# A change to a kernel

A Trainium2 kernel in raw Bass. Each change is traced through the code before it is run; then its result is given, and at the end why.

## The inputs

From the reference program:

~~~python
D_MODEL = 1024
BATCH = 1
SEQ = 2048
DEPTH = 1
HEAD_DIM = 64
N_Q_HEADS = 16
N_KV_HEADS = 4
GROUP = N_Q_HEADS // N_KV_HEADS
ATTN_WIDTH = N_Q_HEADS * HEAD_DIM
KV_WIDTH = N_KV_HEADS * HEAD_DIM
WINDOW = 128
BLOCK = 128
ROT_DIM = HEAD_DIM // 4
ROPE_THETA = 500000.0
NEG_INF = -1e30
LRU_WIDTH = 1024
LRU_BLOCKS = 16
LRU_BLOCK_W = LRU_WIDTH // LRU_BLOCKS
CONV_W = 4
LRU_C = 8.0
MIX_WIDTH = ATTN_WIDTH + LRU_WIDTH
IN_DIM = ATTN_WIDTH + 2 * KV_WIDTH + ATTN_WIDTH + 2 * LRU_WIDTH
SPLITS = tuple(np.cumsum([ATTN_WIDTH, KV_WIDTH, KV_WIDTH, ATTN_WIDTH, LRU_WIDTH]).tolist())
EPS = 1e-6
kernel_name = "hymba_swa_sink_rglru_hybrid"
_drawn_inputs = setup_inputs
def setup_inputs(seed: int = 0) -> dict:
    key = jax.random.key(seed)
    ks = jax.random.split(key, 16)
    f32 = jnp.float32
    x = jax.random.normal(ks[0], (BATCH, SEQ, D_MODEL), f32)
    ln_gain = 1.0 + 0.02 * jax.random.normal(ks[1], (DEPTH, D_MODEL), f32)
    w_in = jax.random.normal(ks[2], (DEPTH, D_MODEL, IN_DIM), f32) * D_MODEL ** -0.5
    sinks = 0.5 * jax.random.normal(ks[3], (DEPTH, N_Q_HEADS), f32)
    conv_w = jax.random.normal(ks[4], (DEPTH, CONV_W, LRU_WIDTH), f32) * CONV_W ** -0.5
    conv_b = 0.02 * jax.random.normal(ks[5], (DEPTH, LRU_WIDTH), f32)
    w_rgate = jax.random.normal(ks[6], (DEPTH, LRU_BLOCKS, LRU_BLOCK_W, LRU_BLOCK_W), f32) * LRU_BLOCK_W ** -0.5
    b_rgate = 0.02 * jax.random.normal(ks[7], (DEPTH, LRU_WIDTH), f32)
    w_igate = jax.random.normal(ks[8], (DEPTH, LRU_BLOCKS, LRU_BLOCK_W, LRU_BLOCK_W), f32) * LRU_BLOCK_W ** -0.5
    b_igate = 0.02 * jax.random.normal(ks[9], (DEPTH, LRU_WIDTH), f32)
    a0 = jax.random.uniform(ks[10], (DEPTH, LRU_WIDTH), f32, 0.9, 0.999)
    sig = a0 ** (1.0 / LRU_C)
    lru_lambda = jnp.log(sig) - jnp.log1p(-sig)
    attn_out_gain = 1.0 + 0.02 * jax.random.normal(ks[11], (DEPTH, ATTN_WIDTH), f32)
    lru_out_gain = 1.0 + 0.02 * jax.random.normal(ks[12], (DEPTH, LRU_WIDTH), f32)
    w_out = jax.random.normal(ks[13], (DEPTH, MIX_WIDTH, D_MODEL), f32) * MIX_WIDTH ** -0.5
    final_gain = 1.0 + 0.02 * jax.random.normal(ks[14], (D_MODEL,), f32)
    return {"x": x, "ln_gain": ln_gain, "w_in": w_in, "sinks": sinks,
            "conv_w": conv_w, "conv_b": conv_b, "w_rgate": w_rgate, "b_rgate": b_rgate,
            "w_igate": w_igate, "b_igate": b_igate, "lru_lambda": lru_lambda,
            "attn_out_gain": attn_out_gain, "lru_out_gain": lru_out_gain,
            "w_out": w_out, "final_gain": final_gain}
def setup_inputs(seed=0):
    import zlib
    import numpy as np
    out = dict(_drawn_inputs(seed))
    spreads = {}
    factors = {'sinks': 8.0,
     'b_rgate': 8.0,
     'b_igate': 8.0,
     'attn_out_gain': 5.649,
     'lru_out_gain': 5.897,
     'final_gain': 2.871}
    for name, (base, spread) in spreads.items():
        noise = np.random.default_rng([zlib.crc32(name.encode()), seed]).standard_normal(out[name].shape)
        drawn = base * np.exp(spread * noise) if base else spread * noise
        out[name] = __import__('jax').numpy.asarray(drawn.astype(out[name].dtype))
    for name, factor in factors.items():
        out[name] = (out[name] * factor).astype(out[name].dtype)
    return out
~~~

## The kernel

This version passes the check below. Parts that the changes do not touch are left out, as marked.

~~~python
from contextlib import ExitStack
import numpy as np
import concourse.bass as bass
from concourse import mybir
F32 = mybir.dt.float32
F32R = mybir.dt.float32r
BF16 = mybir.dt.bfloat16
U8 = mybir.dt.uint8
ALU = mybir.AluOpType
ACT = mybir.ActivationFunctionType
AXX = mybir.AxisListType.X
P = 128
SEQ, D = 2048, 1024
KC = D // P
HD = 64
KV, GQ = 4, 4
BLK = 128
ROT = HD // 4
T = 512
NBLK = T // BLK
NQUART = SEQ // T
NITER = NQUART * KV
LRU_W = 1024
UNITS = LRU_W // P // KV
BW = 64
EPS = 1e-6
MIX = 2048
EC = MIX // P
NTOK = SEQ // P
CONV = 4
BIG = 3.0e38
# ... lines 32 to 41 left out
NR = 16
# ... lines 43 to 49 left out
NPRM = 14
# ... lines 51 to 53 left out
class Signal:
    def __init__(self, ctx, nc, name, per, unit=1, lead=1, ahead=0):
        self.sem = ctx.enter_context(nc.semaphore(name))
# ... lines 57 to 59 left out
    def at(self, n, k):
        return self.sem, n * (self.per * self.unit) + (self.lead * self.per + k) * self.unit
    def one(self):
        self.count += 1
        return self.sem, self.unit
    def two(self):
        self.count += 2
        return self.sem, 2 * self.unit
    def three(self):
        self.count += 3
        return self.sem, 3 * self.unit
# ... lines 71 to 73 left out
class OutProjection:
    def __init__(self, nc, both, b, w_out, y_dram):
        self.nc, self.both, self.b, self.w_out, self.y_dram = nc, both, b, w_out, y_dram
        blocks = lambda ap: ap.rearrange("p s d -> p (s d)").rearrange("p (e t) -> p e t", e=EC)
        self.y_raw = [blocks(both.rows[:, :, :]), blocks(both.rope[:, :, :])]
# ... lines 79 to 82 left out
    def wo(self, e, low):
        if e >= EC // 2:
            return self.rest[:, e - EC // 2, low, :]
        return self.first[:, e // 4, low, e % 4, :]
    def load_w(self, sp, e):
        if e >= WSLOTS:
            sp.wait_ge(*self.b.wo_low.at(e - WSLOTS, 1))
        sp.dma_start(self.both.w_raw[:, e % WSLOTS, :], self.w_out[0, e * P:(e + 1) * P, :]
                     ).then_inc(*self.b.wo_in[e % WSLOTS].one())
    def load_y(self, sp, m, s):
        sp.wait_ge(*self.b.y_low.at(m, 2 * s - 2))
        sp.sem_inc(self.b.settled, 1)
        sp.wait_ge(*self.b.y_sq.at(m, 2 * s - 2))
        sp.sem_inc(self.b.settled, 1)
        sp.dma_start(self.y_raw[s], self.y_dram[:, :, bass.ds(m * (2 * P) + s * P, P)].rearrange("e p t -> p e t")
                     ).then_inc(*self.b.y_in[s].one())
    def high_w(self, act, e):
        s = e % WSLOTS
        act.wait_ge(*self.b.wo_in[s].at(e // WSLOTS, 1))
        self.nc.scalar.activation(self.wo(e, 0), self.both.w_raw[:, s, :], ACT.Copy,
                                  scale=self.both.egain[:, e:e + 1]).then_inc(*self.b.wo_high.one())
# ... lines 104 to 116 left out
    def high_y_group(self, act, m, s, g):
        part = slice(g * (EC // 2), (g + 1) * (EC // 2))
# ... lines 119 to 122 left out
    def low_y_group(self, dve, m, s, g):
        part = slice(g * (EC // 2), (g + 1) * (EC // 2))
# ... lines 125 to 128 left out
    def square_y(self, act, m, s, g):
        act.wait_ge(*self.b.y_part.at(m, 2 * s + g))
        act.wait_ge(*self.b.y_in[s].at(m, 1))
        self.nc.scalar.activation(self.both.sqy[:, :, :], self.y_raw[s][:, g * (EC // 2):(g + 1) * (EC // 2), :],
                                  ACT.Square).then_inc(*self.b.y_sq.one())
    def sum_y(self, dve, m, s, g):
# ... lines 135 to 137 left out
        for i, half in enumerate((4, 2, 1)):
# ... lines 139 to 143 left out
            ins = self.nc.vector.tensor_tensor(to, sqy[:, 0:half, :], sqy[:, half:2 * half, :], ALU.add)
            ins.then_inc(*(self.b.y_part if half == 1 else self.b.y_tree).one())
    def multiply(self, pe, banks, s, e, halves):
        g = e // (EC // 2)
        for j, (y, low) in enumerate(((self.y_hi, 0), (self.y_hi, 1), (self.y_lo, 0))):
            for h in halves:
                last = self.nc.tensor.matmul(banks[:, ACC[s, g][h], :], y[s][:, e, :],
                                             self.wo(e, low)[:, h * (D // 2):(h + 1) * (D // 2)],
                                             start=(e % (EC // 2) == 0 and j == 0),
                                             stop=(e % (EC // 2) == EC // 2 - 1 and j == 2))
        return last
    def chunk(self, pe, banks, s, e):
        last = self.multiply(pe, banks, s, e, range(2))
        if (e + 1) % (EC // 2) == 0:
            last.then_inc(*self.b.product[s].one())
def hymba_kernel(nc, x, ln_gain, w_tiles, sinks, w_gates, w_out, final_gain, channel_params, out_gains,
                 rope_cos, rope_sin, first_cap, out):
    y_dram = nc.dram_tensor("y_scratch", (EC, P, SEQ), F32, kind="Internal").ap()
    ws_dram = nc.dram_tensor("w_split_scratch", (KV, NG, 2, P, D), F32, kind="Internal").ap()
    with ExitStack() as top:
        def sb(name, shape, dt=F32):
            return top.enter_context(nc.sbuf_tensor(name, shape, dt))
        both = Record()
        both.ident = sb("ident", [P, P])
        both.ones = sb("ones", [P, 1])
        both.egain = sb("egain", [P, EC])
        both.w_raw = sb("w_raw", [P, WSLOTS, D])
        both.w_hi = sb("w_hi", [P, WSLOTS, D], F32R)
        both.w_lo = sb("w_lo", [P, WSLOTS, D], F32R)
        both.rows = sb("rows", [P, 2, D])
        both.split = sb("split", [P, 2, 2, KC * T], F32R)
        both.sqy = sb("sqy", [P, EC // 2, P])
        both.part = sb("part", [P, 2, P])
        both.ring = top.enter_context(nc.psum_tensor("ring", [P, RING, T], F32))
        both.rope = sb("rope", [P, 4, T])
        both.y_own = sb("y_own", [P, 2, EC, P], F32R)
        signals_b = signals_of_phase_b(nc, top)
        proj = OutProjection(nc, both, signals_b, w_out, y_dram)
# ... lines 182 to 185 left out
def phase_a(nc, top, block, both, signals_b, proj, x, ln_gain, w_tiles, sinks, w_gates,
# ... lines 187 to 192 left out
    h_hi = both.split[:, :, 0, :].rearrange("p q (k t) -> p q k t", k=KC)
    h_lo = both.split[:, :, 1, :].rearrange("p q (k t) -> p q k t", k=KC)
    with ExitStack() as ctx:
        signals = []
        def sb(name, shape, dt=F32):
            return ctx.enter_context(nc.sbuf_tensor(name, shape, dt))
        def sem(name):
            return top.enter_context(nc.semaphore(name))
        def signal(name, per, unit=1, ahead=0):
# ... lines 202 to 256 stand in the diff
        ps_t, ps_v = (ps_tv[:, i, :].rearrange("p (h t) -> p h t", h=GQ) for i in range(2))
        ps_second = ps_tv[:, :, :].rearrange("p i (h c) -> p (i h) c", h=2)
        scores_of = lambda b: ps_second if b == 1 else ps_s
        consts_in = sem("consts_in")
        zeroed = sem("zeroed")
        prm_step = sem("prm_step")
        prm_act = sem("prm_act")
        pro_x_in = [sem(f"pro_x_in{b}") for b in range(NBLK)]
        ident_made = sem("ident_made")
        prm_in = sem("prm_in")
        gain_in = sem("gain_in")
        x_early_root = sem("x_early_root")
        pro_sq, pro_ms, pro_root, pro_rs, pro_norm, pro_T, pro_hi, pro_lo = (
            sem("pro_" + s) for s in ("sq", "ms", "root", "rs", "norm", "T", "hi", "lo"))
        masks = sem("masks")
        table_in = sem("table_in")
        settled = sem("settled")
# ... lines 274 to 280 left out
        ring_ready = signal("ring_ready", NR, ahead=4)
# ... lines 282 to 307 left out
        scores = signal("scores", NBLK)
        s_cur = signal("s_cur", NBLK)
        s_sel = signal("s_sel", NBLK)
        s_cap = signal("s_cap", 1)
        s_sink = signal("s_sink", 2)
        s_stat = signal("s_stat", NBLK)
        p_exp = signal("p_exp", NBLK * GQ)
        p_den = signal("p_den", NBLK)
        p_norm = signal("p_norm", NBLK)
        p_T = signal("p_T", NBLK)
        p_high = signal("p_high", NBLK)
        p_low = signal("p_low", NBLK)
        p_cur = signal("p_cur", 2 * NBLK)
        pv = signal("pv", NBLK)
        o_lowdone = signal("o_lowdone", NBLK)
        o_sum = signal("o_sum", 2 * NBLK)
        ga_tanh = signal("ga_tanh", 2)
        ya_done = signal("ya_done", NBLK)
        ya_stored = Signal(top, nc, "ya_stored", 1, 16, lead=0)
        ya_out = signal("ya_out", 1)
# ... lines 328 to 338 left out
        one_minus = signal("one_minus", UNITS)
        root = signal("root", UNITS)
        i_x = signal("i_x", UNITS)
        scan_in = signal("scan_in", UNITS)
        scanned = signal("scanned", UNITS)
        h_kept = signal("h_kept", UNITS)
        gl_tanh = signal("gl_tanh", UNITS)
        yl_done = signal("yl_done", UNITS)
        yl_stored = Signal(top, nc, "yl_stored", UNITS, 16, lead=0)
        yl_out = [signal(f"yl_out{u}", 1) for u in range(UNITS)]
        bank = lambda r: ring[:, r % RING, :]
        f = lambda ap: ap.bitcast(F32)
        pro_x = [xb, ya[:, :, :].rearrange("p j t -> p (j t)"),
                 s_sb[:, :, :, :].rearrange("p s h t -> p (s h t)")[:, 0:D],
                 ri_all[:, :, :].rearrange("p u t -> p (u t)")]
# ... lines 354 to 356 left out
        pro_stat = smax[:, 0, :, :]
# ... lines 358 to 365 left out
        def iterations(eng, body):
            for q in range(NQUART - 1):
                par = q % 2
                eng.sem_inc(settled, 1)
                with eng.Fori(0, KV - 1) as g:
                    body(g + q * KV, g, par, q, g + 1, par, q == 0, q == 0, False)
                eng.sem_inc(settled, 1)
                body(q * KV + KV - 1, KV - 1, par, q, 0, 1 - par, q == 0, False, False)
            q = NQUART - 1
            for g in range(KV):
                eng.sem_inc(settled, 1)
                body(q * KV + g, g, q % 2, q, g + 1, q % 2, False, False, g == KV - 1)
        def kept_before(n, i):
            return w_kept[i % WSLOTS].at(n, 2 * (i // WSLOTS))
        def w_there(n, i, split):
            return w_low.at(n, i + 1) if split else w_back[i % WSLOTS].at(n - KV, 2 * (i // WSLOTS + 1))
# ... lines 382 to 385 left out
        def _(sp):
# ... lines 387 to 396 left out
            def load_back(n, i, g):
                prev = i - WSLOTS
                sp.wait_ge(*ring_ready.at(n, RING_OF_GROUP[prev] + 1 - (NR if prev < 0 else 0)))
# ... lines 400 to 413 left out
            def load_tables(col):
                sp.dma_start(cosT[:, :], rope_cos[:, bass.ds(col, T)]).then_inc(table_in, 16)
                sp.dma_start(sinT[:, :], rope_sin[:, bass.ds(col, T)]).then_inc(table_in, 16)
            sp.dma_start(prm[:, 0:C_GAIN + 1, :], channel_params).then_inc(prm_in, 16)
# ... lines 418 to 423 left out
            sp.dma_start(cap[:, :, :], first_cap).then_inc(consts_in, 16)
            sp.dma_start(sink_all[:, :], sinks.broadcast_to([P, KV * GQ])).then_inc(consts_in, 16)
# ... lines 426 to 428 left out
            def load_x(g, q):
                sp.dma_start(xb, x[0, bass.ds((g + (q + 1) * KV) * P, P), :]).then_inc(*x_in.one())
            load_x(0, 0)
            def body(n, g, par, q, following, nxt_par, split, split_next, last):
# ... lines 433 to 444 left out
                if q == NQUART - 1 and g == 0:
                    sp.wait_ge(*ring_ready.at(n, R_XT1 + 1 - NR))
                    sp.wait_ge(*ya_out.at(KV, 0))
                    for u in range(UNITS):
                        sp.wait_ge(*yl_out[u].at(KV, 0))
                    proj.load_y(sp, 0, 0)
                    for s in range(WSLOTS):
                        sp.wait_ge(*w_low.at(KV - 1, GA0 + s + 1))
# ... lines 453 to 480 left out
                else:
                    sp.wait_ge(*q_rot.at(n, 0))
                    sp.wait_ge(*ring_ready.at(n, 0))
# ... lines 484 to 486 left out
                if x_follows(q, nxt_par != par):
                    sp.wait_ge(*ring_ready.at(n, R_XT1 + 1))
# ... lines 489 to 491 left out
        def _(pool):
            nc.gpsimd.memset(ones[:, :], 1.0).then_inc(zeroed, 1)
            nc.gpsimd.memset(v_carry[:, :, :], 0.0).then_inc(zeroed, 1)
            pool.wait_ge(zeroed, 2)
# ... lines 496 to 498 left out
            for s in primed[:early]:
                pool.sem_inc(s.sem, s.prime)
            for ap in (k_carry, x_carry[:, :, :], h_carry[:, :, :]):
                nc.gpsimd.memset(ap, 0.0).then_inc(zeroed, 1)
            def p_current(n, b):
                for k, (src, dst, ready) in enumerate(((p_hi, p_hi_c, p_high), (p_lo, p_lo_c, p_low))):
                    pool.wait_ge(*ready.at(n, b + 1))
                    if k == 0:
                        pool.wait_ge(*pv.at(n, b))
                    pool.sem_inc(settled, 1)
# ... lines 509 to 537 left out
            def write_out(n, g, q):
                for u in range(UNITS):
                    pool.wait_ge(*yl_done.at(n, u + 1))
                    pool.sem_inc(settled, 1)
                    pool.dma_start(y_dram[bass.ds(g * UNITS + (EC // 2 + u), 1), :, q * T:(q + 1) * T].rearrange(
                        "e p t -> p (e t)"), hs[u][:, :]).then_inc(*yl_stored.one())
                pool.wait_ge(*ya_done.at(n, NBLK))
                pool.sem_inc(settled, 1)
                pool.dma_start(y_dram[bass.ds(g * 2, 2), :, q * T:(q + 1) * T].rearrange("e p t -> p e t"),
                               ya[:, :, :]).then_inc(*ya_stored.one())
                pool.wait_ge(*yl_stored.at(n, UNITS))
                for u in range(UNITS):
                    pool.sem_inc(*yl_out[u].one())
                pool.wait_ge(*ya_stored.at(n, 1))
                pool.sem_inc(*ya_out.one())
            def lru_gate(n, u):
                pool.wait_ge(*h_kept.at(n, u + 1))
                pool.wait_ge(*ring_dve.at(n, FREED_BY_DVE.index((R_GL0, R_GL1)[u]) + 1))
                nc.gpsimd.tensor_tensor(hs[u][:, :], hs[u][:, :], gl[:, :], ALU.mult
                                        ).then_inc(*yl_done.one())
# ... lines 558 to 563 left out
        def _(act):
            def split_w(n, i):
# ... lines 566 to 569 left out
                act.wait_ge(*ring_ready.at(m, RING_OF_GROUP[prev] + 1 - (NR if prev < 0 else 0)))
# ... lines 571 to 573 left out
            def square_x(n):
                act.wait_ge(*x_in.at(n, 1))
                act.wait_ge(*x_norm.at(n, 1))
                act.wait_ge(*one_minus.at(n, UNITS))
                nc.scalar.activation(a2[:, :].bitcast(BF16), xb, ACT.Square, accum_out=xs[:, 0:1]
                                     ).then_inc(*x_sq.one())
            def root_x(n):
                act.wait_ge(*x_ms.at(n, 1))
                act.wait_ge(*x_rs.at(n, 1))
                nc.scalar.activation(xs[:, 2:3], xs[:, 1:2], ACT.Sqrt).then_inc(*x_root.one())
            def exp_table():
                nc.scalar.activation(table_sink[:, :], ones[:, :], ACT.Exp).then_inc(x_early_root, 1)
            def high_x(dst, col, half, ps, ready, done):
                act.wait_ge(*ready)
                act.sem_inc(settled, 1)
                nc.scalar.activation(dst[:, half * 4:half * 4 + 4, bass.ds(col, P)],
                                     ps.rearrange("p (k t) -> p k t", k=4), ACT.Copy).then_inc(*done)
            act.wait_ge(zeroed, 1)
            nc.scalar.activation(table_sink[:, :], ones[:, :], ACT.Sqrt).then_inc(x_early_root, 1)
# ... lines 593 to 612 left out
            def take_kv(n):
                act.wait_ge(*ring_ready.at(n, R_KV + 1))
                act.wait_ge(*ring_ready.at(n, R_VT + 1 - NR))
                act.wait_ge(*k_rot.at(n, 0))
                nc.scalar.activation(kraw[:, :], bank(R_KV), ACT.Copy).then_inc(*ring_act.one())
            def take_q(n, j):
                act.wait_ge(*ring_ready.at(n, (R_Q0, R_Q1)[j] + 1))
# ... lines 620 to 622 left out
            def high_k(n):
                act.wait_ge(*k_rot.at(n, 1))
                act.wait_ge(*scores.at(n, NBLK))
# ... lines 626 to 628 left out
            def keep_k(n, g):
                act.wait_ge(*k_low.at(n, 1))
                nc.scalar.activation(k_lo[HD:, :], f(k_lo[0:HD, :]), ACT.Copy).then_inc(*k_low.one())
                nc.scalar.activation(k_carry[:, g, :], krot[:, T:], ACT.Copy).then_inc(*k_low.one())
            def high_q(n, j):
                act.wait_ge(*q_rot.at(n, j + 1))
                act.wait_ge(*scores.at(n, NBLK))
                nc.scalar.activation(q_hi[:, j, :], qrot[:, :], ACT.Copy).then_inc(*q_high.one())
            def take_v(n):
                act.wait_ge(*ring_ready.at(n, R_VT + 1))
# ... lines 639 to 641 left out
            def previous_v(n, g):
                act.wait_ge(*v_kept.at(n, 1))
                nc.scalar.activation(vraw[:, 0, :], v_carry[:, g, :], ACT.Copy).then_inc(*v_prev.one())
            def high_v(n):
                act.wait_ge(*pv.at(n, NBLK))
                act.wait_ge(*v_prev.at(n, 1))
                nc.scalar.activation(v_hl[:, :, 0:HD], vraw[:, :, :], ACT.Copy).then_inc(*v_high.one())
            def high_dv(n):
                act.wait_ge(*pv.at(n, 0))
                act.wait_ge(*dv_raw.at(n, 1))
                nc.scalar.activation(dv_hl[:, :, 0:HD], dvraw[:, :, :], ACT.Copy).then_inc(*dv_high.one())
            act.wait_ge(consts_in, N_CONST * 16)
            act.wait_ge(zeroed, 5)
            act.wait_ge(prm_step, 2)
            nc.scalar.activation(prm[:, C_T1, :], prm[:, C_T0, :], ACT.Exp).then_inc(prm_act, 1)
            take_kv(-1)
            act.wait_ge(prm_step, 3)
            nc.scalar.activation(prm[:, C_T2, :], prm[:, C_T0, :], ACT.Ln).then_inc(prm_act, 1)
# ... lines 660 to 671 left out
            def body(n, g, par, q, following, nxt_par, split, split_next, last):
                def gate_a(j):
                    act.wait_ge(*ring_ready.at(n, (R_GA0, R_GA1)[j] + 1))
                    if j == 0:
                        act.wait_ge(*ya_out.at(n, 0))
                    nc.scalar.activation(ya[:, j, :], bank((R_GA0, R_GA1)[j]), ACT.Tanh, scale=0.5
                                         ).then_inc(*ga_tanh.one())
                def s_copy(b):
                    act.wait_ge(*scores.at(n, b + 1))
                    act.wait_ge(*p_exp.at(n, (b - 1) * GQ))
                    nc.scalar.activation(s_sb[:, b % 2, :, 0:BLK], scores_of(b)[:, :, BLK:], ACT.Copy
                                         ).then_inc(*s_cur.one())
                def s_exp(b):
                    act.wait_ge(*s_stat.at(n, b + 1))
                    act.wait_ge(*p_T.at(n, b - 1))
                    act.sem_inc(settled, 1)
                    for h in range(GQ):
                        nc.scalar.activation(p_sb[:, b % 2, h, :], s_sb[:, b % 2, h, :], ACT.Exp,
                                             bias=smax[:, b % 2, 0, h:h + 1],
                                             accum_out=sden[:, b % 2, 0, h:h + 1]).then_inc(*p_exp.one())
                def high_p(b):
                    act.wait_ge(*p_T.at(n, b + 1))
                    act.wait_ge(*pv.at(n, b))
                    act.wait_ge(*p_cur.at(n, 2 * b))
                    nc.scalar.activation(p_hi[:, :, :], ps_t[:, :, :], ACT.Copy).then_inc(*p_high.one())
                def low_o(b):
                    act.wait_ge(*pv.at(n, b + 1))
# ... lines 699 to 701 left out
                def lru_in(u):
# ... lines 703 to 706 left out
                    act.sem_inc(settled, 1)
                    nc.scalar.activation(xl[:, 0:CONV - 1], x_carry[:, G, :], ACT.Copy).then_inc(*xl_prev.one())
                    act.wait_ge(*ring_ready.at(n, r + 1))
                    act.wait_ge(*i_x.at(n, u + 1 - UNITS))
                    nc.scalar.activation(xl[:, CONV - 1:], bank(r), ACT.Copy).then_inc(*xl_in.one())
                    act.sem_inc(settled, 1)
# ... lines 713 to 717 left out
                    act.sem_inc(settled, 1)
                    nc.scalar.activation(x_carry[:, G, :], xl[:, T:], ACT.Copy).then_inc(*xl_kept.one())
                def high_u(u):
                    act.wait_ge(*u_conv.at(n, 3 * u + 3))
                    act.wait_ge(*(pv.at(n, 0) if u else ring_ready.at(n, R_I0 + 1 - NR)))
                    nc.scalar.activation(u_parts[u][0], cu[u][:, :], ACT.Copy).then_inc(*u_high.one())
                def gate_l(u):
                    act.wait_ge(*ring_ready.at(n, (R_GL0, R_GL1)[u] + 1))
                    act.wait_ge(*yl_done.at(n, u))
# ... lines 727 to 729 left out
                def take_gates(u):
                    G = g * UNITS + u
                    act.wait_ge(*ring_ready.at(n, R_I[u] + 1))
                    act.wait_ge(*scanned.at(n, u + 1 - UNITS))
                    act.sem_inc(settled, 1)
                    for to, r, rows in ((lower, R_R[u], upper), (upper, R_I[u], lower)):
                        nc.scalar.activation(ra[u][to, :], bank(r)[to, :], ACT.Tanh, scale=0.5,
                                             bias=prm[to, C_BR, bass.ds(G, 1)]).then_inc(*gate_r.one())
                        nc.scalar.activation(ri[u][to, :], bank(r)[rows, :], ACT.Tanh, scale=0.5,
                                             bias=prm[to, C_BI, bass.ds(G, 1)]).then_inc(*ring_act.one())
                def first_decay(u):
                    G = g * UNITS + u
                    act.wait_ge(*gate_r.at(n, 2 * u + 2))
                    act.wait_ge(*yl_out[u].at(n, 0))
                    act.sem_inc(settled, 1)
                    nc.scalar.activation(hs[u][:, :], ra[u][:, :], ACT.Tanh, scale=prm[:, C_POS4SP, bass.ds(G, 1)],
                                         bias=prm[:, C_POS4SP, bass.ds(G, 1)]).then_inc(*decay.one())
                def decays(u):
                    G = g * UNITS + u
                    act.wait_ge(*decay.at(n, 3 * u + 1))
                    nc.scalar.activation(ra[u][:, :], ra[u][:, :], ACT.Exp, scale=prm[:, C_NEG4SP, bass.ds(G, 1)],
                                         bias=prm[:, C_NEG4SP, bass.ds(G, 1)]).then_inc(*decay.one())
                    act.wait_ge(*decay.at(n, 3 * u + 2))
                    act.wait_ge(*one_minus.at(n, u))
                    if q < NQUART - 1:
                        act.wait_ge(*x_sq.at(n, 0))
                    nc.scalar.activation(a2[:, :], ra[u][:, :], ACT.Square).then_inc(*decay.one())
# ... lines 757 to 858 left out
        def _(dve):
# ... lines 860 to 887 left out
            def done(ins):
# ... lines 889 to 913 left out
            def turn_k(n, g):
# ... lines 915 to 920 left out
                dve.sem_inc(settled, 1)
                nc.vector.stream_shuffle(swp[0:HD, :], kraw[0:HD, :], SWAP).then_inc(*k_turn.one())
# ... lines 923 to 933 left out
            def turn_q(n, j, whole):
# ... lines 935 to 938 left out
                if j == 0:
                    nc.vector.tensor_tensor(qrot[:, :], qraw[:, :], cosT[:, :], ALU.mult
                                            ).then_inc(*q_turn.one())
                    nc.vector.stream_shuffle(swp[:, :], qraw[:, :], SWAP).then_inc(*q_turn.one())
# ... lines 943 to 946 left out
                else:
                    dve.sem_inc(settled, 1)
                    nc.vector.stream_shuffle(swp[:, :], qraw[:, :], SWAP).then_inc(*q_turn.one())
# ... lines 950 to 979 left out
            dve.wait_ge(zeroed, 5)
# ... lines 981 to 1013 left out
            def body(n, g, par, q, following, nxt_par, split, split_next, last):
# ... lines 1015 to 1026 left out
                def select(b):
                    s = s_sb[:, b % 2, :, 0:BLK]
                    dve.wait_ge(*s_cur.at(n, b + 1))
                    dve.sem_inc(settled, 1)
                    nc.vector.copy_predicated(s, prev_mask[:, :, :], scores_of(b)[:, :, 0:BLK]
                                              ).then_inc(*s_sel.one())
                def top(b):
                    s = s_sb[:, b % 2, :, 0:BLK]
                    dve.wait_ge(*s_sel.at(n, b + 1))
                    if b == 0:
                        if par == 0:
                            nc.vector.tensor_tensor(s, s, cap[:, q // 2, :].unsqueeze(1).broadcast_to([P, GQ, BLK]), ALU.min).then_inc(*s_cap.one())
                        else:
                            dve.sem_inc(s_cap.sem, 1)
                        dve.wait_ge(*s_cap.at(n, 1))
                        dve.wait_ge(*s_sink.at(n, 2))
                    dve.sem_inc(settled, 1)
                    nc.vector.tensor_reduce(out=smax[:, b % 2, 0, :], in_=s_sb[:, b % 2, :, :], op=ALU.max, axis=AXX,
                                            negate=True).then_inc(*s_stat.one())
                def softmax_b(b):
                    dve.wait_ge(*p_exp.at(n, GQ * (b + 1)))
                    nc.vector.reciprocal(sden[:, b % 2, 1, :], sden[:, b % 2, 0, :]).then_inc(*p_den.one())
# ... lines 1049 to 1056 left out
                def add_o(b):
                    dve.wait_ge(*o_lowdone.at(n, b + 1))
                    dve.wait_ge(*ya_done.at(n, b))
                    pair = lambda ap, s: ap[:, 2 * s:2 * s + 2, :]
                    for s in range(2):
                        nc.vector.tensor_tensor(o_sb[s * HD:(s + 1) * HD, :, :], pair(ps_v[0:HD], s),
                                                pair(o_low, s), ALU.add).then_inc(*o_sum.one())
                def gate_o(b):
# ... lines 1065 to 1068 left out
                    nc.vector.tensor_tensor(y, y, o_sb[:, :, :], ALU.mult).then_inc(*ya_done.one())
# ... lines 1070 to 1097 left out
                def one_less(u):
                    dve.wait_ge(*decay.at(n, 3 * u + 3))
                    stt(out=hs[u][:, :], in0=a2[:, :], scalar=1.0, in1=hs[u][:, :], op0=ALU.add,
                        op1=ALU.mult).then_inc(*one_minus.one())
                def input_x(u):
                    dve.wait_ge(*ring_act.at(n, FREED_BY_ACT.index((R_I0, R_I1)[u]) + 1))
                    stt(out=ri[u][:, :], in0=ri[u][:, :], scalar=1.0, in1=cu[u][:, :], op0=ALU.add,
                        op1=ALU.mult).then_inc(*i_x.one())
                def lru_tail(u):
                    dve.wait_ge(*root.at(n, u + 1))
                    dve.wait_ge(*i_x.at(n, u + 1))
                    nc.vector.tensor_tensor(ri[u][:, :], ri[u][:, :], hs[u][:, :], ALU.mult).then_inc(*scan_in.one())
                def lru_gate(u):
                    dve.wait_ge(*h_kept.at(n, u + 1))
                    dve.wait_ge(*ring_dve.at(n, FREED_BY_DVE.index((R_GL0, R_GL1)[u]) + 1))
                    nc.vector.tensor_tensor(hs[u][:, :], hs[u][:, :], gl[:, :], ALU.mult).then_inc(*yl_done.one())
                def lru_scan(u):
# ... lines 1115 to 1117 left out
                    dve.wait_ge(*one_minus.at(n, u + 1))
                    nc.vector.tensor_tensor_scan(hs[u][:, :], ra[u][:, :], ri[u][:, :], h_carry[:, G, :],
                                                 ALU.mult, ALU.add).then_inc(*scanned.one())
                    dve.wait_ge(*scanned.at(n, u + 1))
# ... lines 1122 to 1234 left out
        def _(pe):
# ... lines 1236 to 1241 left out
            pe.wait_ge(zeroed, 2)
# ... lines 1243 to 1254 left out
            def project_first(i):
# ... lines 1256 to 1262 left out
                last.then_inc(*ring_ready.one())
            def project(n, i, par, split, turned=True):
# ... lines 1265 to 1271 left out
                if turned:
                    last.then_inc(*ring_ready.one())
                else:
                    last.then_inc(*ring_ready.three())
            def turn_v(n):
# ... lines 1277 to 1281 left out
                last.then_inc(*ring_ready.one())
# ... lines 1283 to 1286 left out
            def body(n, g, par, q, following, nxt_par, split, split_next, last):
                def score(b):
# ... lines 1289 to 1296 left out
                    for j in range(2):
                        for i, (v, k) in enumerate(((q_hi, k_hi), (q_hi, k_lo), (q_lo, k_hi))):
                            for half in range(2):
                                rows = slice(half * HD, (half + 1) * HD)
                                last = mm(scores_of(b)[:, 2 * half + j, :], v[rows, j, b * BLK:(b + 1) * BLK],
                                          k[rows, b * BLK:(b + 2) * BLK], start=(i == 0), stop=(i == 2))
                    last.then_inc(*scores.one())
                def turn_p(b):
# ... lines 1305 to 1308 left out
                    for h in range(GQ):
                        last = nc.tensor.transpose(ps_t[:, h, :], p_sb[:, b % 2, h, 0:BLK], ident[:, :])
                    last.then_inc(*p_T.one())
                def weigh_v(b):
# ... lines 1313 to 1317 left out
                    terms = ((v_hl, p_hi), (v_hl, p_lo), (dv_hl, p_hi_c), (dv_hl, p_lo_c))
# ... lines 1319 to 1322 left out
                    last.then_inc(*pv.one())
                def gates(u):
# ... lines 1325 to 1329 left out
                    hi, lo = u_parts[u]
                    for i, (w, v) in enumerate(((gw_hi, hi), (gw_hi, lo), (gw_lo, hi))):
                        for half in range(2):
                            rows = slice(half * BW, (half + 1) * BW)
                            ins = mm(bank((R_R, R_I)[half][u]), w[rows, u, :], v[rows, :], start=(i == 0), stop=(i == 2))
                            if i == 2:
                                ins.then_inc(*ring_ready.one())
                def turn_x():
                    pe.wait_ge(*x_norm.at(n, 1))
                    for half in range(2):
# ... lines 1340 to 1344 left out
                        last.then_inc(*ring_ready.one())
# ... lines 1346 to 1377 left out
                else:
                    pe.wait_ge(*signals_b.wo_low.at(3, 1))
                    proj.chunk(pe, ring, 0, 3)
                    pe.wait_ge(*ring_act.at(n, FREED_BY_ACT.index(R_I1) + 1))
# ... lines 1382 to 1396 left out
        written = 2 * (NQUART - 1) + KV
        of_x = (x_in, x_sq, x_ms, x_root, x_rs, x_norm, h_high)
        for sig in signals:
            if sig not in (s_cap, w_high, w_low, *w_in_dma, *w_kept, *w_back):
                sig.checked(written - KV if sig in of_x else written, -sig.ahead)
        done = Record()
        done.ring_ready = ring_ready
        done.ring_act = ring_act
        done.ring_dve = ring_dve
        done.ya_done = ya_done
        done.p_low = p_low
# ... lines 1408 to 1414 stand in the diff
    b.all = []
    def signal(name, per, unit=1):
        s = Signal(top, nc, name, per, unit)
        b.all.append(s)
        return s
    b.wo_in = [signal(f"wo_in{s}", 1, 16) for s in range(WSLOTS)]
    b.wo_high = signal("wo_high", 1)
    b.wo_low = signal("wo_low", 1)
    b.y_in = [signal(f"y_in{s}", 1, 16) for s in range(2)]
# ... lines 1424 to 1428 left out
    b.y_stat = signal("y_stat", 2)
    b.y_mean = signal("y_mean", 4)
# ... lines 1431 to 1433 left out
    b.product = [signal(f"product{s}", 2) for s in range(2)]
    b.added = signal("added", 4)
    b.sq_done = signal("sq_done", 2)
    b.mean = signal("mean", 2)
    b.rooted = signal("rooted", 2)
    b.recip = signal("recip", 2)
    b.normed = signal("normed", 2)
    b.res_free = [signal(f"res_free{s}", 1) for s in range(2)]
    b.stored = [Signal(top, nc, f"stored{s}", 1, 16, lead=0) for s in range(2)]
# ... lines 1443 to 1449 stand in the diff
    with ExitStack() as ctx:
        def sb(name, shape, dt=F32):
            return ctx.enter_context(nc.sbuf_tensor(name, shape, dt))
        proj.rest = sb("wo_rest", [P, EC // 2, 2, D], F32R)
        res = sb("res", [P, 2, D])
        fgain = sb("fgain", [P, D])
        rms = sb("rms", [P, 2, 3, 2])
        stat = sb("stat", [P, 2, 4])
        acc = ctx.enter_context(nc.psum_tensor("acc_b", [P, 4, D // 2], F32))
# ... lines 1459 to 1461 left out
        stat_ps = lambda s: acc[:, ACC[s, 1][0], 0:2]
        y_raw = proj.y_raw
        junk = both.w_hi[:, 2, :]
        STEPS = NTOK // 2
        at_step = lambda m, s: bass.ds(m * (2 * P) + s * P, P)
        @block.sync
        def _(sp):
            def load_x(m, s):
                sp.wait_ge(*b.res_free[s].at(m, 0))
# ... lines 1471 to 1483 stand in the diff
                         ).then_inc(b.fgain_in, 16)
            proj.load_y(sp, 1, 1)
            load_x(1, 0)
            load_x(1, 1)
            with sp.Fori(2, STEPS) as m:
                for s in range(2):
                    proj.load_y(sp, m, s)
                    load_x(m, s)
            for h in range(2):
# ... lines 1493 to 1497 left out
        def _(pool):
            def store(m, s):
                pool.wait_ge(*b.normed.at(m, s + 1))
                pool.sem_inc(b.settled, 1)
                pool.dma_start(out[0, at_step(m, s), :], res[:, s, :]).then_inc(*b.stored[s].one())
                pool.wait_ge(*b.stored[s].at(m, 1))
                pool.sem_inc(b.res_free[s].sem, 1)
# ... lines 1505 to 1509 left out
        def _(act):
            def root_y(m, s):
                act.wait_ge(*b.y_mean.at(m, 2 * s + 2))
                nc.scalar.activation(rms[:, s, 1, :], rms[:, s, 0, :], ACT.Sqrt).then_inc(*b.y_root.one())
            def mean_square(m, s):
                act.wait_ge(*b.added.at(m, 2 * s + 2))
                nc.scalar.activation(junk, res[:, s, :], ACT.Square, accum_out=stat[:, s, 0:1]
                                     ).then_inc(*b.sq_done.one())
                act.wait_ge(*b.mean.at(m, s + 1))
                nc.scalar.activation(stat[:, s, 2:3], stat[:, s, 1:2], ACT.Sqrt).then_inc(*b.rooted.one())
            proj.square_y(act, 0, 0, 0)
            proj.high_w(act, 7)
# ... lines 1522 to 1541 stand in the diff
                proj.square_y(act, 1, 0, g)
            mean_square(0, 0)
            mean_square(0, 1)
            def step(m, s):
                root_y(m, s)
                proj.high_y(act, m + s, 1 - s)
                for g in range(2):
                    proj.square_y(act, m + s, 1 - s, g)
                mean_square(m, s)
            with act.Fori(1, STEPS - 1) as m:
# ... lines 1552 to 1562 left out
        def _(dve):
# ... lines 1564 to 1607 left out
            for e in range(13, EC):
# ... lines 1609 to 1614 left out
            dve.wait_ge(b.fgain_in, 16)
# ... lines 1616 to 1657 left out
        def _(pe):
# ... lines 1659 to 1664 left out
            banks = lambda e: acc if e >= EC // 2 else both.ring
# ... lines 1666 to 1677 left out
            pe.wait_ge(*a.p_low.at(NITER, 0))
            pe.wait_ge(*a.o_sum.at(NITER, 0))
# ... lines 1680 to 1726 left out
def constants():
# ... lines 1728 to 1730 left out
    cap = np.full((P, 2, BLK), BIG, np.float32)
# ... lines 1732 to 1765 left out
~~~

## The check

Each version is built for the chip and then run in the instruction-level simulator with its race detector on. The run must end, and the outputs must be finite and agree with the reference within bounds. A version can fail by a data race, a semaphore race, a deadlock, NaN or inf, wrong values, a read of memory that it has not written, or a refusal by the build. The simulator fills memory that was never written with NaN and refuses most reads of bytes that still belong to an earlier tile.

## Change 1, to the kernel above

~~~diff
--- before.py
+++ after.py
@@ -202,55 +202,55 @@
             s = Signal(top, nc, name, per, unit, lead=2, ahead=ahead)
             signals.append(s)
             return s
-        xs = sb("x_stat", [P, 4])
-        table_sink = sb("table_sink", [P, 1])
-        cosT, sinT, kraw, swp = (both.rope[:, i, :] for i in range(4))
-        prev_mask = sb("prev_mask", [P, GQ, BLK], U8)
-        cap = sb("cap", [P, 2, BLK])
-        sink_all = sb("sink_all", [P, KV * GQ])
-        sink_pairs = sink_all[:, :].rearrange("p (j s) -> p j s", s=2)
-        prm = sb("prm", [P, NPRM, LRU_W // P])
+        q_hi = sb("q_hi", [P, 2, T], F32R)
+        q_lo = sb("q_lo", [P, 2, T], F32R)
         krot = sb("krot", [HD, BLK + T])
         k_hi = sb("k_hi", [P, BLK + T], F32R)
         k_lo = sb("k_lo", [P, BLK + T], F32R)
-        kc_ol = sb("kc_ol", [P, KV, BLK])
-        k_carry, o_low = kc_ol[0:HD], kc_ol[HD:]
-        vraw = sb("vraw", [P, 1 + NBLK, HD])
-        v_hl = sb("v_hl", [P, 1 + NBLK, 2 * HD], F32R)
-        dvraw = sb("dvraw", [P, NBLK, HD])
-        dv_hl = sb("dv_hl", [P, NBLK, 2 * HD], F32R)
-        v_carry = sb("v_carry", [P, KV, HD])
         qraw = sb("qraw", [P, T])
         qrot = sb("qrot", [P, T])
-        q_hi = sb("q_hi", [P, 2, T], F32R)
-        q_lo = sb("q_lo", [P, 2, T], F32R)
+        xl = sb("xl", [P, CONV - 1 + T])
+        a2 = sb("a2", [P, T])
+        gw_raw = sb("gw_raw", [P, UNITS, P])
+        gw_hi = sb("gw_hi", [P, UNITS, P], F32R)
+        gw_lo = sb("gw_lo", [P, UNITS, P], F32R)
+        u_hi = sb("u_hi", [P, T], F32R)
+        u_lo = sb("u_lo", [P, T], F32R)
+        vraw = sb("vraw", [P, 1 + NBLK, HD])
+        dvraw = sb("dvraw", [P, NBLK, HD])
+        v_carry = sb("v_carry", [P, KV, HD])
+        cu = [sb(f"cu{u}", [P, T]) for u in range(UNITS)]
+        ra = [sb(f"ra{u}", [P, T]) for u in range(UNITS)]
+        ri_all = sb("ri", [P, UNITS, T])
+        ri = [ri_all[:, u, :] for u in range(UNITS)]
+        gl = sb("gl", [P, T])
+        v_hl = sb("v_hl", [P, 1 + NBLK, 2 * HD], F32R)
+        dv_hl = sb("dv_hl", [P, NBLK, 2 * HD], F32R)
         s_sb = sb("s_sb", [P, 2, GQ, BLK + 1])
         p_sb = sb("p_sb", [P, 2, GQ, BLK + 1])
-        smax = sb("smax", [P, 2, 4, GQ])
-        sden = sb("sden", [P, 2, 2, GQ])
         p_hi = sb("p_hi", [P, GQ, BLK], F32R)
         p_lo = sb("p_lo", [P, GQ, BLK], F32R)
         p_hi_c = sb("p_hi_c", [P, GQ, BLK], F32R)
         p_lo_c = sb("p_lo_c", [P, GQ, BLK], F32R)
-        o_sb = sb("o_sb", [P, 2, BLK])
-        ya = sb("ya", [P, 2, T])
-        xl = sb("xl", [P, CONV - 1 + T])
-        cu = [sb(f"cu{u}", [P, T]) for u in range(UNITS)]
-        u_hi = sb("u_hi", [P, T], F32R)
-        u_lo = sb("u_lo", [P, T], F32R)
         by_token = lambda w: w[:, :, :].rearrange("p h t -> p (h t)")
         u_parts = [(u_hi[:, :], u_lo[:, :]), (by_token(p_hi), by_token(p_lo))]
-        ra = [sb(f"ra{u}", [P, T]) for u in range(UNITS)]
-        a2 = sb("a2", [P, T])
-        ri_all = sb("ri", [P, UNITS, T])
-        ri = [ri_all[:, u, :] for u in range(UNITS)]
-        gl = sb("gl", [P, T])
         hs = [sb(f"hs{u}", [P, T]) for u in range(UNITS)]
+        kc_ol = sb("kc_ol", [P, KV, BLK])
+        k_carry, o_low = kc_ol[0:HD], kc_ol[HD:]
+        prev_mask = sb("prev_mask", [P, GQ, BLK], U8)
+        cap = sb("cap", [P, 2, BLK])
+        smax = sb("smax", [P, 2, 4, GQ])
+        sden = sb("sden", [P, 2, 2, GQ])
         x_carry = sb("x_carry", [P, LRU_W // P, CONV - 1])
         h_carry = sb("h_carry", [P, LRU_W // P, 1])
-        gw_raw = sb("gw_raw", [P, UNITS, P])
-        gw_hi = sb("gw_hi", [P, UNITS, P], F32R)
-        gw_lo = sb("gw_lo", [P, UNITS, P], F32R)
+        xs = sb("x_stat", [P, 4])
+        table_sink = sb("table_sink", [P, 1])
+        sink_all = sb("sink_all", [P, KV * GQ])
+        sink_pairs = sink_all[:, :].rearrange("p (j s) -> p j s", s=2)
+        ya = sb("ya", [P, 2, T])
+        o_sb = sb("o_sb", [P, 2, BLK])
+        prm = sb("prm", [P, NPRM, LRU_W // P])
+        cosT, sinT, kraw, swp = (both.rope[:, i, :] for i in range(4))
         ring = both.ring
         ps_s = ctx.enter_context(nc.psum_tensor("ps_s", [P, GQ, 2 * BLK], F32))
         ps_tv = ctx.enter_context(nc.psum_tensor("ps_tv", [P, 2, T], F32))
@@ -1408,7 +1408,8 @@
         done.o_sum = o_sum
         done.ya_out = ya_out
         done.yl_out = yl_out
-        done.zeroed = zeroed
+        done.scores, done.pv, done.one_minus, done.i_x = scores, pv, one_minus, i_x
+        done.scanned, done.yl_done = scanned, yl_done
         return done
 def signals_of_phase_b(nc, top):
     b = Record()
@@ -1443,7 +1444,7 @@
     sem = lambda name: top.enter_context(nc.semaphore(name))
     (b.half_product, b.half_added, b.half_sq, b.half_mean, b.half_root, b.half_normed, b.half_out) = (
         sem("half_" + s) for s in ("product", "added", "sq", "mean", "root", "normed", "out"))
-    b.over, b.fgain_in, b.settled = sem("phase_a_over"), sem("fgain_in"), sem("settled_b")
+    b.fgain_in, b.settled = sem("fgain_in"), sem("settled_b")
     return b
 def phase_b(nc, block, both, b, proj, a, x, final_gain, out):
     ones = both.ones
@@ -1471,13 +1472,16 @@
                 sp.dma_start(res[:, s, :], x[0, at_step(m, s), :]).then_inc(*b.x_in[s].one())
             for e in range(7, 10):
                 proj.load_w(sp, e)
-            proj.load_w(sp, 10)
-            sp.wait_ge(b.over, 1)
-            proj.load_w(sp, 11)
+            for e in range(10, 13):
+                proj.load_w(sp, e)
+            sp.wait_ge(*a.pv.at(NITER, 0))
+            sp.wait_ge(*a.ya_out.at(NITER, 0))
+            for u in range(UNITS):
+                sp.wait_ge(*a.yl_out[u].at(NITER, 0))
             load_x(0, 0)
-            proj.load_w(sp, 12)
+            proj.load_w(sp, 13)
             proj.load_y(sp, 1, 0)
-            for e in range(13, EC):
+            for e in range(14, EC):
                 proj.load_w(sp, e)
             load_x(0, 1)
             sp.dma_start(fgain[:, :], final_gain.rearrange("(o d) -> o d", o=1).broadcast_to([P, D])
@@ -1522,20 +1526,24 @@
             proj.square_y(act, 0, 0, 1)
             act.wait_ge(*a.ring_ready.at(NITER - 1, R_GA1 + 1))
             proj.high_y_group(act, 0, 1, 1)
-            act.wait_ge(*a.ya_done.at(NITER, 0))
-            act.wait_ge(*a.ya_out.at(NITER, 0))
-            for u in range(UNITS):
-                act.wait_ge(*a.yl_out[u].at(NITER, 0))
-            act.sem_inc(b.over, 1)
+            act.wait_ge(*a.scores.at(NITER, 0))
             proj.high_w(act, 8)
             proj.square_y(act, 0, 1, 0)
             proj.high_w(act, 9)
             proj.square_y(act, 0, 1, 1)
+            act.wait_ge(*a.one_minus.at(NITER, 0))
+            act.wait_ge(*a.ring_ready.at(NITER - 1, R_I1 + 1))
+            act.wait_ge(*a.i_x.at(NITER, 0))
             proj.high_w(act, 10)
             proj.high_w(act, 11)
             root_y(0, 0)
-            for e in range(12, EC):
-                proj.high_w(act, e)
+            proj.high_w(act, 12)
+            act.wait_ge(*a.scanned.at(NITER, 0))
+            act.wait_ge(*a.yl_done.at(NITER, 0))
+            proj.high_w(act, 13)
+            act.wait_ge(*a.pv.at(NITER, 0))
+            proj.high_w(act, 14)
+            proj.high_w(act, 15)
             root_y(0, 1)
             proj.high_y(act, 1, 0)
             for g in range(2):
~~~

### Trace

**1. Hunks in order.**
- Hunk 1: phase A's SBUF tiles are declared in a new order. Shapes and dtypes stay the same.
- Hunk 2: `done.zeroed` goes. `scores, pv, one_minus, i_x, scanned, yl_done` are exported.
- Hunk 3: the semaphore `b.over` goes.
- Hunk 4 (SP): weight loads 11 and 12 move ahead of the waits. The `over` wait becomes `pv`, `ya_out` and `yl_out`. Load 13 moves ahead of `load_y(1, 0)`.
- Hunk 5 (Act): one combined wait is split into waits placed before `high_w` 8, 10, 13 and 14.

**2. New map, bytes per partition from the start of phase A's scope.**
- q_hi 0, q_lo 4096, krot 8192, k_hi 10752, k_lo 13312, qraw 15872, qrot 17920.
- xl 19968 (2060 bytes; any rounding shifts what follows by about 20), a2 22028, gw_raw 24076, gw_hi 25100, gw_lo 26124.
- u_hi 27148, u_lo 29196, vraw 31244, dvraw 32524, v_carry 33548, cu0 34572, cu1 36620.
- ra0 38668, ra1 40716, ri 42764, gl 46860, v_hl 48908, dv_hl 51468, s_sb 53516, p_sb 57644.
- p_hi 61772, p_lo 63820, p_hi_c 65868, p_lo_c 67916, hs0 69964, hs1 72012, kc_ol 74060.
- prev_mask 76108, cap 76620, smax 77644, sden 77772, x_carry 77836, h_carry 77932, then xs through prm.

The total is unchanged, so space is not in question.

**3. Phase B over that map.** `wo_rest` is 8 x 2 x 4096 = 65536 bytes. Chunk e begins at (e-8) x 8192, with its high half first and its low half 4096 later. `res` is 65536-73728, `fgain` 73728-77824, `rms` 77824-77872 and `stat` 77872-77904. Act writes the high half in `high_w`. The low half follows `wo_high`; its body is left out.

**4. Chunks 8 and 9.** Chunk 8 covers q_hi and q_lo. Chunk 9 covers krot, k_hi, k_lo and the head of qraw. `act.wait_ge(*a.scores.at(NITER, 0))` precedes both. All score matmuls have then finished reading q and k, and the rotations and splits feeding them came earlier. `keep_k`'s reads of krot and k_lo raise `k_low`, which `score(0)` waits for. Nothing is open here.

**5. Chunk 10.** The high half, 16384-20480, covers qraw, qrot and the head of xl. The low half covers the rest of xl, a2 and the head of gw_raw. `one_minus.at(NITER, 0)` says `one_less` has read a2 for both units. For xl, the convolution feeds cu, then `high_u`, then `gates(1)`, which raises ring_ready for R_I1. Act waits for that at `a.ring_ready.at(NITER - 1, R_I1 + 1)`. That same count closes gw_hi and gw_lo, since gates(1) raises it on its last matmul, with `half` = 1. gw_raw's loader is unprinted, but its splits precede those matmuls.

**6. Chunk 11.** The high half, 24576-28672, covers the gw tiles and part of u_hi. R_I1 closes them. The low half covers u_lo, vraw and 244 bytes of dvraw. Could vraw or dvraw still be read, since `pv` is named only before chunk 14? Act's phase A function contains `low_o(b)`, which does `act.wait_ge(*pv.at(n, b + 1))`. At b=3 of the last iteration Act has passed the final weigh_v. All v splits feed that, so Act holds the fact already.

**7. Chunk 12.** It spans 32768-40960 and includes ra0, which `tensor_tensor_scan` reads, yet the `scanned` wait comes after `proj.high_w(act, 12)`. Is ra0 overwritten under the scan? `high_w` writes `self.wo(e, 0)`, only 32768-36864: dvraw, v_carry, cu0 and the first 244 bytes of cu1. ra0 starts at 38668, in the low half. That half comes from `low_w`, which like `lru_scan` is DVE work. The scan is followed by `dve.wait_ge(*scanned.at(n, u + 1))`, so DVE passes the scan before any phase B instruction. cu's last reader is `input_x`, closed by `i_x.at(NITER, 0)`. v_carry's last writer is unprinted, while Act's `previous_v` waits for `v_kept.at(n, 1)`. The half split keeps the order sound.

**8. Chunk 13.** The high half covers ra1 from 40960 and ri, both read by the scan, and `scanned.at(NITER, 0)` precedes it. The low half covers the rest of ri, gl and the first bytes of v_hl. Both DVE and Pool have an `lru_gate` reading gl, and both raise `yl_done`. The wait is for the full total, so increment order cannot satisfy it early. The low half follows Act's high write and inherits that wait. v_hl falls to pv as in step 6.

**9. Chunks 14 and 15.** They cover v_hl, dv_hl, s_sb, p_sb, p_hi and part of p_lo. The explicit `pv.at(NITER, 0)` precedes both. Exponentials, transposes, Pool's copies into p_hi_c and p_lo_c, and weigh_v itself all lie before the final pv. The second unit's use of p_hi and p_lo in gates ended at R_I1.

**10. res and fgain through DMA.** res covers the end of p_lo, p_hi_c, p_lo_c, hs0 and most of hs1. SP waits for pv, then `ya_out`, then each `yl_out[u]`. Pool raises the latter only after `yl_stored.at(n, UNITS)`, so the stores have finished reading hs. fgain adds the end of hs1, kc_ol, prev_mask, cap, smax and part of sden. `ya_out` follows ya_done, which follows `add_o`'s reads of o_low and the masking. k_carry's last Act write precedes the last iteration's softmax work on the same queue.

**11. rms and stat.** They land on the end of sden and on x_carry. sden's use ends before p_T. x_carry is last copied by Act in `lru_in`, before the `decay` increments that DVE waits for. `stat` and the root column of `rms` are Act's own writes. ya, o_sb, xs and prm lie above 77904, so dropping Act's `ya_done` wait frees nothing that is reused.

**12. Deadlock.** SP issues loads 7 to 12 before its new waits, and each needs only older wo_low values. Act can therefore reach chunk 12 without SP passing them. The waited signals come from phase A on PE, DVE and Pool. Load 13 waits for `wo_low.at(13 - WSLOTS, 1)`, an older chunk, and needs nothing from load_y(1, 0). `load_y(1, 0)` needs y_low and y_sq of step 0, whose squares Act issues first. Act's sequence of highs, squares and roots is unchanged. No cycle appears.

**13. Removed names and PSUM.** Printed uses of `b.over` are all removed. A use of `a.zeroed` or `b.over` in unprinted phase B lines cannot be checked. PE's phase B guards `p_low` and `o_sum` stay, so `acc_b` remains protected. load_y(1, 0) still follows the ya_out and yl_out waits.

**14. Weighing.** The riskiest access is chunk 12 beside ra0. It closes because high_w touches only the first 4096 bytes and DVE has already waited for `scanned`. Next is vraw under chunk 11, closed by low_o's pv wait. What remains are unprinted users of gw_raw, v_carry or the removed names. The forecast is a pass.

Verdict before the run: it passes the check (chance of passing: 82 in 100).

### Result

The version passed the check. It also gave the right result on a Trainium2 chip.

## Why change 1 passed

A near version failed with a data race:

~~~text
RaceCondition: Single-core race (core 0)
WRITE(rms) without proper synchronization with prior op READ(ya) that updates ya_stored to 256, but this WRITE only waited on ya_stored >= 240. The prior op is SDMA packets on SWDGE queue 0 (qPoolDynamic) engines 0,1,2,3,4,5,6,7,8,9,10,11,12,13,14,15 (#47 on engine 0).
Prior Instruction I-1604 :  PL DMACopy out=[dt.float32@y_scratch_set+1574400:[[2048, 128], [262144, 2], [1, 512]]] in=[dt.float32@ya_set:[[1024, 128], [512, 2], [1, 512]]] queue=qPoolDynamic mode=Copy oob_is_err=True cce_op=AluOpType.bypass single_packet=False ant_dge_precooked=False  update:S[ya_stored]+=16
[cut]
~~~

From that version to this one:

~~~diff
--- before.py
+++ after.py
@@ -236,20 +236,20 @@
         u_parts = [(u_hi[:, :], u_lo[:, :]), (by_token(p_hi), by_token(p_lo))]
         hs = [sb(f"hs{u}", [P, T]) for u in range(UNITS)]
+        kc_ol = sb("kc_ol", [P, KV, BLK])
+        k_carry, o_low = kc_ol[0:HD], kc_ol[HD:]
+        prev_mask = sb("prev_mask", [P, GQ, BLK], U8)
+        cap = sb("cap", [P, 2, BLK])
+        smax = sb("smax", [P, 2, 4, GQ])
+        sden = sb("sden", [P, 2, 2, GQ])
+        x_carry = sb("x_carry", [P, LRU_W // P, CONV - 1])
+        h_carry = sb("h_carry", [P, LRU_W // P, 1])
+        xs = sb("x_stat", [P, 4])
+        table_sink = sb("table_sink", [P, 1])
+        sink_all = sb("sink_all", [P, KV * GQ])
+        sink_pairs = sink_all[:, :].rearrange("p (j s) -> p j s", s=2)
         ya = sb("ya", [P, 2, T])
         o_sb = sb("o_sb", [P, 2, BLK])
-        kc_ol = sb("kc_ol", [P, KV, BLK])
-        k_carry, o_low = kc_ol[0:HD], kc_ol[HD:]
-        x_carry = sb("x_carry", [P, LRU_W // P, CONV - 1])
-        h_carry = sb("h_carry", [P, LRU_W // P, 1])
-        smax = sb("smax", [P, 2, 4, GQ])
-        sden = sb("sden", [P, 2, 2, GQ])
-        xs = sb("x_stat", [P, 4])
-        table_sink = sb("table_sink", [P, 1])
+        prm = sb("prm", [P, NPRM, LRU_W // P])
         cosT, sinT, kraw, swp = (both.rope[:, i, :] for i in range(4))
-        prev_mask = sb("prev_mask", [P, GQ, BLK], U8)
-        cap = sb("cap", [P, 2, BLK])
-        sink_all = sb("sink_all", [P, KV * GQ])
-        sink_pairs = sink_all[:, :].rearrange("p (j s) -> p j s", s=2)
-        prm = sb("prm", [P, NPRM, LRU_W // P])
         ring = both.ring
         ps_s = ctx.enter_context(nc.psum_tensor("ps_s", [P, GQ, 2 * BLK], F32))
~~~

Change 1 drops Act's `act.wait_ge(*a.ya_out.at(NITER, 0))`, so no printed Act wait orders the last store from `ya` before `root_y(0, 0)`. The new waits cover `scores`, `one_minus`, `ring_ready`, `i_x`, `scanned`, `yl_done` and `pv`. In the kernel before the change, that Act wait gave this order, and `b.over` passed it on to SP. Now the address of `ya` must keep it clear of phase B's small tiles.

Counting from q_hi, `hs1` ends at 74060 and `rms` is at 77824-77872. In the near version `ya` followed `hs` directly, at 74060-78156, so `rms` lay inside it. The message says so: a write of `rms` that waited only on `ya_stored >= 240` (15 stores of 16) meets the sixteenth store's read of `ya`, which brings 256. The message is cut before the writer, so its engine is not shown.

In this version the line `ya = sb("ya", [P, 2, T])` stands after `sink_all`. Without rounding, `ya` starts at 78048, above the end of `stat` at 77904. `res` and `fgain` stay behind SP's own waits for `ya_out` and `yl_out`. `rms` now overlaps the end of `sden` and part of `x_carry`, both finished earlier. The rule, from code and message: bytes still read by a DMA may be rewritten by an engine only once that DMA is known complete, as its full increment shows.

The trace in hindsight. The forecast was right. Step 11 decided it: `ya` lies above 77904, so the dropped wait frees nothing reused; recounted without rounding, `ya` starts at 78048. One clause there is false: "`stat` and the root column of `rms` are Act's own writes". The printed Act lines write only columns 0 and 2 of `stat`; column 1 comes from elsewhere, behind `b.mean`. Step 14 ranked ra0 riskiest, but the near run failed at `rms` and `ya`. Step 7's claim that `low_w` is DVE work and Step 6's last `low_o` call rest on left-out lines. The pass settles, for the checker, the doubts over gw_raw, v_carry and the removed names.

To carry over. When tiles of one phase are reordered and a later phase reuses their bytes, add up the offsets of even the smallest later tiles. Then check each overlap against the waits its writer still has, completion of the last DMA store included.
